# Two-layer encoder block with latent, forgetting-gate and memory attention

A Trainium2 kernel in Tile, and a series of changes to it. Each change is traced through the code, then its result is given.

For each of two layers, `layer` projects the input into chunks and gates kept in the DRAM tiles `cd` and `gd`, then prepares memory, rope and low-rank data through generators and forget-gate data in `forget`. `attn` walks the units of memory, forgetting and latent attention: each unit issues its scores and softmax, advances the background generators it is given (`sg`, and `pj` for memory and forgetting units), and runs the value product of an earlier unit. TensorE forms products and transposes in PSUM, ScalarE and VectorE split results into high and low parts, and GpSimd does bias and normalisation work. Most 128 by 1024 operands share SBUF tag `u` with 30 slots, while weights and smaller tiles use tags `w` and `x`. Tracked accesses to tiles order the engines and DMAs, and a slot passes on once the last reader of its tile has finished.

## The inputs

The reference program's inputs, by name, type and shape:

~~~text
x_prompt: float32 [1, 1024, 1024]
x_sample: float32 [8, 16, 1024]
cache_mla_latent: float32 [2, 8, 512, 256]
cache_mla_krope: float32 [2, 8, 512, 64]
cache_fox_k: float32 [2, 8, 512, 4, 64]
cache_fox_v: float32 [2, 8, 512, 4, 64]
cache_fox_logf: float32 [2, 8, 512, 4]
cache_mem_k: float32 [2, 8, 256, 4, 64]
cache_mem_v: float32 [2, 8, 256, 4, 64]
mem_prompt: float32 [1, 256, 1024]
w_in: float32 [2, 1024, 2756]
b_fox_f: float32 [2, 4]
mla_q_norm: float32 [2, 384]
mla_kv_norm: float32 [2, 256]
w_uq: float32 [2, 384, 768]
w_ukv: float32 [2, 256, 1024]
w_mem_kv: float32 [2, 1024, 512]
w_out: float32 [2, 1024, 1024]
ln_g: float32 [2, 1024]
ln_b: float32 [2, 1024]
~~~

## The kernel

This version passes the check below. Parts that the changes do not touch are left out, as marked.

~~~python
from contextlib import ExitStack
import numpy as np
import concourse.bass as bass
import concourse.tile as tile
from concourse import mybir
from concourse._compat import with_exitstack
F32 = mybir.dt.float32
F32R = mybir.dt.float32r
AF = mybir.ActivationFunctionType
ALU = mybir.AluOpType
AX = mybir.AxisListType.X
P = 128
D = 1024
L = 2
NT = 8
NB = 8
TS = 16
PAST = 512
NMEM = 256
RQ = 384
RKV = 256
EPS = 1e-6
MLA_SCALE = float((128 + 64) ** -0.5)
S64 = 0.125
ALPHA = float((2 * L) ** 0.25)
BIG = 1e30
C_Q, C_KV, C_KR, C_GM = 0, 384, 640, 704
C_FQ, C_FK, C_FV, C_FL, C_GF = 1216, 1472, 1728, 1984, 1988
C_MQ, C_GE = 2244, 2500
U_SLOTS = 30
W_SLOTS = 4
X_SLOTS = 12
P_SLOTS = 5
T_SLOTS = 2
PD = 1
ORD = (0, 1, 2, 3, 4, 5, 8, 6, 7)
DRAIN = 4
PERM = 1
PERF = 1
PER = 1
PERT = 8
SKIP = 4
ST_BUFS = 4
XST_BUFS = 4
G_BUFS = 2
TH_BUFS = 3
SPR_BUFS = 3
QV_BUFS = 2
LAGM = 1
LAGF = 1
LAGA = 1
RPOOL = (1, 3, 5, 7)
JF = (2, 3, 1, 0)
JA = (0, 2, 1, 3)
PAIRS = ("cq01", "cq2kv0", "kv1kf", "fk", "fv", "mq", "fq", "gf", "gm0", "gm1", "ge")
CHUNKS = {"cq01": (0, 1), "cq2kv0": (2, 3), "kv1kf": (4, 5), "fk": (6, 7), "fv": (8, 9), "mq": (10, 11), "fq": (12, 13)}
GATES = {"gm0": (0, 1), "gm1": (2, 3), "gf": (4, 5), "ge": (6, 7)}
class Enc:
    def __init__(self, tc, ctx, ins, outs):
# ... lines 60 to 63 left out
        pool = lambda name, bufs, **kw: ctx.enter_context(tc.tile_pool(name=name, bufs=bufs, **kw))
# ... lines 65 to 79 left out
    def nm(self, s):
        self.n += 1
        return f"{s}_{self.n}"
    def u(self, shape, dt=F32, name="u"):
        return self.up.tile(shape, dt, tag="u", name=self.nm(name))
    def w(self, shape, dt=F32, name="w"):
        return self.wp.tile(shape, dt, tag="w", name=self.nm(name))
    def x(self, shape, dt=F32, name="x"):
        return self.xp.tile(shape, dt, tag="x", name=self.nm(name))
    def pw(self, shape, dt=F32, name="pw"):
        return self.sp.tile(shape, dt, tag="pw", bufs=P_SLOTS, name=self.nm(name))
    def ptw(self, shape=(P, 2, 512), dt=F32R, name="ptw"):
        return self.sp.tile(list(shape), dt, tag="ptw", bufs=T_SLOTS, name=self.nm(name))
    def st(self, shape, dt=F32, name="st"):
        return self.sp.tile(shape, dt, tag="st", bufs=ST_BUFS, name=self.nm(name))
    def xst(self, shape, dt=F32, name="xst"):
        return self.sp.tile(shape, dt, tag="xst", bufs=XST_BUFS, name=self.nm(name))
    def g(self, shape, dt=F32, name="g"):
        return self.sp.tile(shape, dt, tag="g", bufs=G_BUFS, name=self.nm(name))
    def th(self, shape, dt=F32, name="th"):
        return self.sp.tile(shape, dt, tag="th", bufs=TH_BUFS, name=self.nm(name))
    def col(self, w=1, name="col"):
        return self.sp.tile([P, w], F32, tag=f"col{w}", bufs=4, name=self.nm(name))
    def xcol(self, w=1, name="xcol"):
        return self.sp.tile([P, w], F32, tag=f"xcol{w}", bufs=4, name=self.nm(name))
    def pss(self):
        return self.ps_s.tile([P, 512], F32, tag="s", name=self.nm("pss"))
    def pst(self):
        return self.ps_t.tile([P, 512], F32, tag="t", name=self.nm("pst"))
    def pso(self):
        return self.ps_o.tile([P, 256], F32, tag="o", name=self.nm("pso"))
    def psx(self):
        return self.ps_x.tile([P, 512], F32, tag="x", name=self.nm("psx"))
    def psj(self):
        return self.psw()[:, 0:256]
    def psw(self):
        return self.pss() if self.bg else self.psx()
    def load(self, dst, src):
        self.nc.sync.dma_start(dst, src)
    def store(self, dst, src):
        self.nc.sync.dma_start(dst, src)
    def f(self, ap):
        return ap.bitcast(F32)
    def split(self, hi, lo, ps, scale=None):
        nc = self.nc
        if scale is None:
            nc.scalar.copy(hi, ps)
            nc.vector.tensor_tensor(lo, ps, self.f(hi), op=ALU.subtract)
        else:
            nc.scalar.activation(hi, ps, AF.Copy if isinstance(scale, float) else AF.Identity, scale=scale)
            nc.vector.scalar_tensor_tensor(lo, ps, scale, self.f(hi), op0=ALU.mult, op1=ALU.subtract)
    def wsplit(self, hi, lo, raw):
# ... lines 132 to 134 left out
        (self.nc.vector if dve else self.nc.gpsimd).tensor_tensor(lo, raw, self.f(hi), op=ALU.subtract)
    def mm3(self, ps, pairs, first=True, last=True):
        n = len(pairs)
        for x, ((ah, al), (bh, bl)) in enumerate(pairs):
# ... lines 139 to 141 left out
    def mm(self, ps, lhsT, rhs, start=True, stop=True):
        self.nc.tensor.matmul(ps, lhsT, rhs, start=start, stop=stop)
    def tr(self, out, in_):
        k = in_.shape[0]
        self.nc.tensor.transpose(out, in_, self.ident[:k, :k])
    def consts(self):
        nc, i = self.nc, self.i
        c = lambda shape, name: self.cst.tile(shape, F32, name=name)
# ... lines 150 to 162 left out
    def xop(self):
        return [(self.u([P, 2, 512], F32R, "xh"), self.u([P, 2, 512], F32R, "xl")) for _ in range(2)]
    def xraw(self):
        return [self.x([P, 512], name="xr") for _ in range(4)]
    def xkeep(self):
        t = [self.w([P, 2, 512], name="xk") for _ in range(2)]
        return [t[k // 2][:, k % 2, :] for k in range(4)]
# ... lines 170 to 178 left out
    def pe(self):
        return self.sp.tile([P, 512], F32, tag="spr", bufs=SPR_BUFS, name=self.nm("pe"))
# ... lines 181 to 235 left out
    def project(self, l, X, XS):
# ... lines 237 to 241 left out
        T = self.wsums(raws)
        def prod(ps, B, A):
            self.mm3(ps, [((B[0][:, k, :], B[1][:, k, :]), tuple(t[:, k % 2, :] for t in X(A)[k // 2])) for k in range(4)])
        def part(ps, B, a):
            xs = XS()
            self.mm3(ps, [(tuple(t[:, a * 4 + k, :] for t in xs), (B[0][:, k, :], B[1][:, k, :])) for k in range(4)], a == 0, a == 1)
        for n, name in enumerate(PAIRS):
            if n:
                T = self.wsums(raws)
# ... lines 251 to 286 left out
            B0, B1 = N0, N1
    def cout(self, name, chunk, half, a, b, t=None):
        nc = self.nc
        t = self.x([P, 512], name="co") if t is None else t
# ... lines 291 to 301 left out
    def sout(self, l, name, ps):
        nc, o = self.nc, self.o
        sx = self.sx
        if name == "cq01":
            self.h8 = self.sp.tile([P, 384], F32, tag="qv", bufs=QV_BUFS, name=self.nm("h8"))
# ... lines 307 to 339 left out
    def norm8(self, l):
# ... lines 341 to 353 left out
        self.cqs = self.sp.tile([P, 3, P], F32, tag="qv", bufs=QV_BUFS, name=self.nm("cqs"))
# ... lines 355 to 370 left out
    def mem_prep(self, l):
        nc = self.nc
        M = []
        for a in range(2):
            raw = self.pw([P, 4, 256], name="memx")
            self.load(raw, self.i["mem_t"][a])
            for b in range(2):
                hi, lo = self.x([P, 2, 256], F32R, "mxh"), self.x([P, 2, 256], F32R, "mxl")
                self.split(hi, lo, raw[:, 2 * b:2 * b + 2, :])
                M.append((hi, lo))
        def raws(src):
            out = []
            for a in range(2):
# ... lines 384 to 387 left out
        W = self.wprep(raws(self.i["w_mk"][l]))
        yield
        def proj(ps, t, W):
            self.mm3(ps, [(tuple(m[:, k % 2, t * P:(t + 1) * P] for m in M[k // 2]), W[k])
                          for k in range(8)])
        KH = [self.x([P, 2, 256], F32R, "mkh") for _ in range(2)]
        KL = [self.x([P, 2, 256], F32R, "mkl") for _ in range(2)]
        V = [self.x([P, 4, P], F32R, "mv") for _ in range(2)]
        r = raws(self.i["w_mv"][l])
        for t in range(2):
            ps = self.psj()
            proj(ps, t, W)
            s = self.sp.tile([P, 4, 2, 64], F32, tag="spr", bufs=SPR_BUFS, name=self.nm("kd"))
# ... lines 401 to 410 left out
        W = self.wprep(r)
# ... lines 412 to 422 left out
    def twice(self, chunk, e, dst):
        for a in range(2):
            self.load(dst[a * 64:a * 64 + 64], self.cd[chunk][e * 64:e * 64 + 64, :])
    def qhead(self, chunk, e, scale):
        t = self.u([P, D], name="qraw")
        self.twice(chunk, e, t)
        q = self.u([P, D], F32R, "q")
        self.nc.scalar.activation(q, t, AF.Copy, scale=scale)
        b = slice(64 - e * 64, 128 - e * 64)
        self.nc.vector.scalar_tensor_tensor(q[b], t[b], scale, self.f(q[b]), op0=ALU.mult, op1=ALU.subtract)
        return q
    def gate(self, c, j, r=slice(0, P)):
        g = self.g([P, 256])
        self.load(g[r], self.gd[c][r, j * 256:(j + 1) * 256])
        return g
    def norm(self, p, sm, col):
        rs = col()
        self.nc.vector.reciprocal(rs, sm)
        self.nc.gpsimd.tensor_scalar(p, p, rs, 1.0, op0=ALU.mult, op1=ALU.mult)
    def xsoft(self, pss, p, n):
        self.soft(pss, p, n, self.xcol, [(0, 512), (512, 640)] if n == 640 else None)
    def cuts(self, n):
        m = n if n <= 512 else (512 if n != 640 else 320)
        return [(0, m)] + ([(m, n)] if m < n else [])
    def soft(self, pss, p, n, col=None, cut=None):
        nc = self.nc
        col = col or self.col
# ... lines 450 to 461 left out
        self.norm(p[:, :n], sm[:, one], col)
    def soft_bias(self, pss, p, n, col=None):
        nc = self.nc
        col = col or self.col
# ... lines 466 to 472 left out
    def pv(self, Ps, nks, mmf):
        nkb = max(nks)
        both = min(nks)
        order = [0] + list(range(both, nkb)) + list(range(1, both))
        for g in range(0, nkb, 2):
            ps = self.pst()
            pieces = []
            c = 0
            for kb in order[g:g + 2]:
                qs = [x for x in range(2) if kb < nks[x]]
                for x in qs:
                    self.tr(ps[:, c + (x - qs[0]) * P:c + (x - qs[0] + 1) * P], Ps[x][:, kb * P:(kb + 1) * P])
                w = len(qs) * P
                if both > 1:
                    pieces.append((kb, slice(c, c + w), slice(qs[0] * P, 256), kb == 0, kb == order[-1]))
                else:
                    pieces += [(kb, slice(c + (x - qs[0]) * P, c + (x - qs[0] + 1) * P), slice(x * P, (x + 1) * P),
                                kb == 0, kb == nks[x] - 1) for x in qs]
                c += w
            pt = self.ptw()
            self.split(pt[:, 0, :c], pt[:, 1, :c], ps[:, :c])
            for kb, cs, qc, first, last in pieces:
                mmf(pt, cs, kb, qc, first, last)
    def pv64(self, po, v, pt, cs, qc, first, last, thin):
        h, l = pt[:, 0, cs], pt[:, 1, cs]
        if thin:
            self.mm(po[0:64, qc], v[:, 0:64], h, first, False)
            self.mm(po[0:64, qc], v[:, 64:128], h, False, False)
            self.mm(po[0:64, qc], v[:, 0:64], l, False, last)
        elif first:
            self.mm(po[:, qc], v, h, True, False)
            self.mm(po[0:64, qc], v[:, 0:64], l, False, False)
        else:
            self.mm(po[0:64, qc], v[:, 0:64], l, False, False)
            self.mm(po[:, qc], v, h, False, last)
    def o64(self, ps, c, e, j, thin=False):
        nc = self.nc
        r = slice(e * 64, e * 64 + 64)
        g = self.gate(c, j, r)
        t = self.th([P, 256])
        if thin:
            nc.vector.tensor_tensor(t[r], ps[0:64, :], g[r], op=ALU.mult)
        else:
            nc.scalar.copy(t[64:128, :], ps[64:128, :])
            nc.vector.tensor_tensor(t[0:64, :], ps[0:64, :], t[64:128, :], op=ALU.add)
            nc.vector.tensor_tensor(t[r], t[0:64, :], g[r], op=ALU.mult)
        self.store(self.md[j][r, c, :], t[r])
    def mem_attn(self, q, KV, h):
        nc = self.nc
        KH, KL, V = KV
        e = h % 2
        for j in range(4):
            ps = self.pss()
            pr = self.pw([P, 2, 256], name="pm")
            nmx, sm = self.col(2), self.col(2)
            for x in range(2):
                tk = slice((2 * j + x) * P, (2 * j + x + 1) * P)
                s = ps[:, x * 256:(x + 1) * 256]
                self.mm(s, q[:, tk], KH[e][:, h // 2, :], True, False)
                self.mm(s, q[:, tk], KL[e][:, h // 2, :], False, True)
            nc.vector.tensor_reduce(nmx, ps.rearrange("p (x k) -> p x k", x=2), axis=AX, op=ALU.max, negate=True)
            for x in range(2):
                nc.scalar.activation(pr[:, x, :], ps[:, x * 256:(x + 1) * 256], AF.Exp, bias=nmx[:, x:x + 1], accum_out=sm[:, x:x + 1])
            rs = self.col(2)
            nc.vector.reciprocal(rs, sm)
            for x in range(2):
                nc.gpsimd.tensor_scalar(pr[:, x, :], pr[:, x, :], rs[:, x:x + 1], 1.0, op0=ALU.mult, op1=ALU.mult)
            def later(j=j, pr=pr):
                po = self.pso()
                def f(pt, cs, kb, qc, first, last):
                    self.pv64(po, V[kb][:, h, :], pt, cs, qc, first, last, False)
                self.pv([pr[:, 0, :], pr[:, 1, :]], (2, 2), f)
                self.o64(po, 6 + h // 2, e, j)
            yield later
    def fox_kv(self, l, p):
        nc = self.nc
        K = []
        for e in range(2):
            t = self.w([P, D], name="fkr")
            self.twice(6 + p, e, t)
            hi, lo = self.u([P, D], F32R, "fkh"), self.u([P, D], F32R, "fkl")
            nc.scalar.copy(hi, t)
            nc.vector.tensor_tensor(lo, t, self.f(hi), op=ALU.subtract)
            K.append((hi, lo))
            yield
        t = self.u([P, D], name="fvr")
        self.load(t, self.cd[8 + p])
        V = [self.x([P, 2, 2, P], F32R, "fv") for _ in range(4)]
        for g in range(2):
            pt = self.pst()
            for a in range(4):
                kb = g * 4 + a
                self.tr(pt[:, a * P:(a + 1) * P], t[:, kb * P:(kb + 1) * P])
            for b in range(2):
                src = pt[:, b * 256:b * 256 + 256].rearrange("p (k e d) -> p k e d", k=2, e=2)
                v = V[g * 2 + b]
                self.split(v[:, :, :, 0:64], v[:, :, :, 64:128], src)
            yield
        self.fkv = K, V
    def fox_attn(self, q, KV, h, ckb, ncq):
        nc = self.nc
        K, V = KV
        e = h % 2
        for j in JF:
            pr = []
            for x in range(2):
                i = 2 * j + x
                n = (i + 1) * P
                tk = slice(i * P, (i + 1) * P)
                p = self.pw([P, D], name="pf")
                nc.gpsimd.tensor_scalar(p[:, :n], ckb[:, :n], 1.0, ncq[:, h, i:i + 1], op0=ALU.mult, op1=ALU.add)
                nc.gpsimd.affine_select(p[:, n - P:n], p[:, n - P:n], pattern=[[-1, P]], compare_op=ALU.is_ge,
                                        fill=BIG, base=0, channel_multiplier=1)
                pss = []
                for a in range(0, n, 512):
                    b = min(n, a + 512)
                    ps = self.pss()
                    self.mm(ps[:, :b - a], q[:, tk], K[e][0][:, a:b], True, False)
                    self.mm(ps[:, :b - a], q[:, tk], K[e][1][:, a:b], False, True)
                    pss.append(ps)
                self.soft_bias(pss, p, n)
                pr.append(p)
            def later(j=j, pr=pr):
                po = self.pso()
                def f(pt, cs, kb, qc, first, last):
                    self.pv64(po, V[kb // 2][:, kb % 2, e, :], pt, cs, qc, first, last, j == 0)
                self.pv(pr, (2 * j + 1, 2 * j + 2), f)
                self.o64(po, 4 + h // 2, e, j, j == 0)
            yield later
    def forget(self, l):
        nc = self.nc
        bf = self.sp.tile([P, 4], F32, tag="bf", bufs=1, name=self.nm("bf"))
        self.load(bf, self.i["b_fox_f"][l:l + 1, :].partition_broadcast(P))
        sm = self.xst([P, 5, 9, 4], name="lf")
        x, ax, uu, w, t = (sm[:, n] for n in range(5))
        nc.vector.tensor_tensor(x, self.early[:, :, 0:4], bf.unsqueeze(1).broadcast_to([P, 9, 4]), op=ALU.add)
        nc.vector.scalar_tensor_tensor(ax, x, -1.0, x, op0=ALU.mult, op1=ALU.min)
        nc.scalar.activation(uu, ax, AF.Exp)
        nc.vector.tensor_scalar(w, uu, 2.0, None, op0=ALU.add)
        nc.vector.reciprocal(w, w)
        nc.vector.tensor_tensor(uu, uu, w, op=ALU.mult)
        nc.vector.tensor_tensor(w, uu, uu, op=ALU.mult)
        nc.vector.tensor_scalar(t, w, 2.0 / 17, None, op0=ALU.mult)
        for k in range(15, 1, -2):
            nc.vector.scalar_tensor_tensor(t, t, 2.0 / k, w, op0=ALU.add, op1=ALU.mult)
        nc.vector.scalar_tensor_tensor(t, t, 2.0, uu, op0=ALU.add, op1=ALU.mult)
        nc.vector.scalar_tensor_tensor(x, x, 0.0, t, op0=ALU.min, op1=ALU.subtract)
        self.store(self.o["p_logf"][l, 0].rearrange("(i p) h -> p i h", p=P), x[:, 0:8, :])
        self.store(self.o["s_logf"][l].rearrange("b t h -> (b t) h"), x[:, 8, :])
        self.store(self.lsd, x[:, 8, :])
        ex = self.xst([P, 8, 4], name="lex")
        nc.gpsimd.memset(ex[:, 0, :], 0.0)
        for i in range(1, 8):
            nc.gpsimd.tensor_tensor(ex[:, i, :], ex[:, i - 1, :], x[:, i - 1, :], op=ALU.add)
        ps = self.psj()
        v = ps[:, 0:32].rearrange("p (i h) -> p i h", i=8)
        self.mm(v, self.tri, x[:, 0:8, :], True, False)
        self.mm(v, self.ones, ex, False, True)
        cum = self.sp.tile([P, 4, 8], F32, tag="cum", bufs=1, name=self.nm("cum"))
        ncq = self.sp.tile([P, 4, 8], F32, tag="ncq", bufs=1, name=self.nm("ncq"))
        vt = ps[:, 0:32].rearrange("p (i h) -> p h i", i=8)
        nc.scalar.copy(cum, vt)
        nc.vector.tensor_scalar(ncq, cum, -1.0, None, op0=ALU.mult)
        pt = self.pst()
        self.tr(pt[0:32, 0:P], cum.rearrange("p h i -> p (h i)"))
        s = self.st([32, P])
        nc.scalar.copy(s, pt[0:32, 0:P])
        self.store(self.ckd.rearrange("h (i t) -> (h i) t", t=P), s)
        return ncq
    def ckb(self, h):
        t = self.u([P, D], name="ckb")
        self.load(t, self.ckd[h:h + 1, :].partition_broadcast(P))
        return t
    def rope(self, dst, src, i, nh, eng):
        c = self.cos[:, i, :].unsqueeze(1).broadcast_to([P, nh, 32])
        s = self.sin[:, i, :].unsqueeze(1).broadcast_to([P, nh, 32])
        t = [self.sp.tile([P, 4, 32], F32, tag="th", bufs=TH_BUFS, name=self.nm("rt"))[:, :nh, :] for _ in range(2)]
        x1, x2 = src[:, :, 0:32], src[:, :, 32:64]
        eng.tensor_tensor(t[0], x2, s, op=ALU.mult)
        eng.tensor_tensor(t[1], x2, c, op=ALU.mult)
# ... lines 653 to 655 left out
        eng.tensor_tensor(dst[:, :, 32:64], dst[:, :, 32:64], t[1], op=ALU.add)
    def rstd(self, ss, n):
        self.nc.gpsimd.tensor_scalar(ss, ss, 1.0 / n, EPS, op0=ALU.mult, op1=ALU.add)
        self.nc.gpsimd.tensor_tensor(ss, ss, self.mhalf, op=ALU.pow)
    def early_rows(self, l):
# ... lines 661 to 665 left out
        kr = self.u([P, 8, 2, 64], name="kr")
        kr8 = self.st([P, 1, 2, 64], name="kr8")
        for g in range(2):
            pt = self.pst()
            for a in range(4):
                self.tr(pt[:, a * P:(a + 1) * P], t[:, (g * 4 + a) * P:(g * 4 + a + 1) * P])
            nc.scalar.copy(early[:, g * 4:g * 4 + 4, :], pt.rearrange("p (a c) -> p a c", a=4)[:, :, 0:96])
        yield
        for dst, r in ((kr, slice(0, 8)), (kr8, slice(8, 9))):
            n = r.stop - r.start
            tmp = self.pw([P, 2, 8, 32], name="rt")[:, :, 0:n]
# ... lines 677 to 683 left out
            nc.vector.tensor_tensor(k1, k1, tmp[:, 0], op=ALU.subtract)
            nc.vector.tensor_tensor(k2, k2, tmp[:, 1], op=ALU.add)
            nc.gpsimd.tensor_copy(dst[:, :, 1, :], dst[:, :, 0, :])
        self.store(o["p_kr"][l, 0].rearrange("(a p) r -> p a r", p=P), kr[:, :, 0, :])
        self.store(o["s_kr"][l].rearrange("b t r -> (b t) r"), kr8[:, 0, 0, :])
        yield
        KR = self.kr = self.u([P, D], F32R, "krh"), self.u([P, D], F32R, "krl")
        for g in range(2):
            pt = self.pst()
            for a in range(4):
                self.tr(pt[:, a * P:(a + 1) * P], kr[:, g * 4 + a].rearrange("p a d -> p (a d)"))
            self.split(KR[0][:, g * 512:g * 512 + 512], KR[1][:, g * 512:g * 512 + 512], pt)
        pt = self.pst()
        self.tr(pt[:, 0:P], kr8.rearrange("p o a d -> p (o a d)"))
        nc.scalar.copy(self.krt, pt[:, 0:P])
        yield
    def lowrank(self, l):
        nc = self.nc
        raws, sq = [], []
        for c in (3, 4, 0, 1, 2):
            t = self.u([P, D], name="lr")
            self.load(t, self.cd[c])
            raws.append((c, t))
        for c, t in raws:
            q = self.u([P, D], name="sq")
            nc.scalar.activation(q, t, AF.Square)
            if c not in (0, 3):
                nc.gpsimd.tensor_tensor(sq[-1], sq[-1], q, op=ALU.add)
            else:
                sq.append(q)
        yield
        rs = []
        for q, n in zip(sq, (RKV, RQ)):
            r = self.u([P, D], name="rs")
            for c in (slice(0, 512), slice(512, D)):
                ps = self.psw()
                self.mm(ps, self.ones, q[:, c])
                nc.vector.tensor_scalar(r[:, c], ps, 1.0 / n, EPS, op0=ALU.mult, op1=ALU.add)
                nc.gpsimd.tensor_tensor(r[:, c], r[:, c], self.mhalf.broadcast_to([P, 512]), op=ALU.pow)
            rs.append(r)
            yield
        out = {}
        for c, t in raws:
            kv = c > 2
            nc.vector.scalar_tensor_tensor(t, t, self.ng[:, c:c + 1], rs[0 if kv else 1], op0=ALU.mult, op1=ALU.mult)
            if kv:
                self.store(self.o["p_lat"][l, c - 3], t)
            hi, lo = self.u([P, D], F32R, "lrh"), self.u([P, D], F32R, "lrl")
            nc.scalar.copy(hi, t)
            nc.gpsimd.tensor_tensor(lo, t, self.f(hi), op=ALU.subtract)
            out[c] = hi, lo
            yield
        self.lr = [out[c] for c in range(3)], [out[c] for c in (3, 4)]
    def qrope(self, l, CQ):
        nc = self.nc
        raw = self.w([P, 3, 256], name="raw")
        self.load(raw, self.i["w_uqr"][l])
        hi = self.w([P, 3, 256], F32R, "wh")
        lo = self.w([P, 3, 256], F32R, "wl")
        self.wsplit(hi, lo, raw)
        QR = [self.u([P, D], F32R, "qr") for _ in range(4)]
        pt = None
        for i in range(8):
            ps = self.psj()
            self.mm3(ps, [(tuple(t[:, i * P:(i + 1) * P] for t in CQ[k]), (hi[:, k, :], lo[:, k, :])) for k in range(3)])
            q = self.qturn(ps, i, self.st)
            if i % 2 == 0:
                pt = self.pst()
            v = pt.rearrange("p (g t) -> p g t", g=2)
            for g in range(2):
                self.tr(v[:, g, (i % 2) * P:(i % 2 + 1) * P], q[:, 2 * g:2 * g + 2, :].rearrange("p h c -> p (h c)"))
            if i % 2 == 1:
                c = slice((i // 2) * 256, (i // 2 + 1) * 256)
                for h in range(4):
                    e, g = h % 2, h // 2
                    a, b = slice(e * 64, e * 64 + 64), slice(64 - e * 64, 128 - e * 64)
                    self.split(QR[h][a, c], QR[h][b, c], v[a, g, :], scale=MLA_SCALE)
                yield
        self.qr = QR
# ... lines 763 to 768 left out
    def s_qrope(self, l, dst):
        w = self.w([P, 3, 256], name="wr")
        self.load(w, self.i["w_uqr"][l])
        ps = self.psj()
        for k in range(3):
            self.mm(ps, self.cqs[:, k, :], w[:, k, :], k == 0, k == 2)
        q = self.qturn(ps, 8, self.st)
        yield
        pt = self.pst()
        for g in range(2):
            self.tr(pt[:, g * P:(g + 1) * P], q[:, 2 * g:2 * g + 2, :].rearrange("p h c -> p (h c)"))
        Q = self.pw([P, 4, 2, 64], name="qrs")
        self.nc.gpsimd.memset(Q, 0.0)
        for h in range(4):
            e, g = h % 2, h // 2
            src = pt[e * 64:e * 64 + 64, g * P:(g + 1) * P].rearrange("p (a b t) -> p a b t", b=2, t=TS)
            for b in range(2):
                self.nc.scalar.activation(Q[b * 64:b * 64 + 64, :, b, h * TS:(h + 1) * TS], src[:, :, b, :], AF.Copy, scale=MLA_SCALE)
        self.store(dst, Q.rearrange("p a b r -> p a (b r)"))
        yield
    def qput(self, q, h, src, scale=1.0):
        self.nc.scalar.activation(q[:, :, :, h * TS:(h + 1) * TS], src.rearrange("p (a b t) -> p a b t", b=2, t=TS), AF.Copy, scale=scale)
    def qlat(self, l, dst):
        nc = self.nc
        QL = self.pw([P, 2, 4, 2, 64], name="ql")
        for h in range(4):
            raw = self.w([P, 5, P], name="wl")
            self.load(raw[:, 0:3, :], self.i["w_uqn"][l, h])
            self.load(raw[:, 3:5, :], self.i["w_ukt"][l, h])
            ps = self.psj()
            for k in range(3):
                self.mm(ps[:, 0:P], raw[:, k, :], self.cqs[:, k, :], k == 0, k == 2)
            qn = self.st([P, P], name="qn")
            nc.scalar.activation(qn, ps[:, 0:P], AF.Copy, scale=MLA_SCALE)
            yield
            ps = self.psj()
            for c in range(2):
                self.mm(ps[:, c * P:(c + 1) * P], raw[:, 3 + c, :], qn)
            for c in range(2):
                self.qput(QL[:, c], h, ps[:, c * P:(c + 1) * P])
            yield
        self.store(dst, QL.rearrange("p c a b r -> p c a (b r)"))
    def mla_v(self, l, LT, p):
        nc = self.nc
        raw = self.w([P, 2, 2, P], name="raw")
        self.load(raw, self.i["w_ukv_v"][l, p])
        wt = self.w([P, 2, 2, 256], F32R, "wv")
        self.wsplit(wt[:, 0], wt[:, 1], raw.rearrange("p k h c -> p k (h c)"))
        V = [(self.u([P, 4, 2, P], F32R, "vh"), self.u([P, 4, 2, P], F32R, "vl")) for _ in range(2)]
        for i in range(8):
            ps = self.psj()
            self.mm3(ps, [(tuple(t[:, i * P:(i + 1) * P] for t in LT[c]), (wt[:, 0, c, :], wt[:, 1, c, :])) for c in range(2)])
            self.split(V[i // 4][0][:, i % 4], V[i // 4][1][:, i % 4], ps.rearrange("p (h d) -> p h d", h=2))
            if i % 2:
                yield V
    def wmla(self, src, l, h, k):
        raw = self.w([P, k, P], name="raw")
        self.load(raw, self.i[src][l, h])
# ... lines 827 to 829 left out
    def mla_x(self, src, l, X, h, scale=None):
        k = len(X)
        wt = self.wmla(src, l, h, k)
        T = (self.u([P, D], F32R, "xnh"), self.u([P, D], F32R, "xnl"))
        for c in (slice(0, 512), slice(512, D)):
            ps = self.psw()
            self.mm3(ps, [((wt[:, 0, x, :], wt[:, 1, x, :]), tuple(t[:, c] for t in X[x])) for x in range(k)])
            self.split(T[0][:, c], T[1][:, c], ps, scale=scale)
            yield T
    def mla_attn(self, Q, K, QR, KR, V, h):
        nc = self.nc
        e = h % 2
        for j in JA:
# ... lines 843 to 862 left out
            def later(j=j, pr=pr):
                po = self.pso()
                def f(pt, cs, kb, qc, first, last):
                    vh, vl = (t[:, kb % 4, e, :] for t in V[kb // 4])
                    self.mm(po[:, qc], vh, pt[:, 0, cs], first, False)
                    self.mm(po[:, qc], vh, pt[:, 1, cs], False, False)
                    self.mm(po[:, qc], vl, pt[:, 0, cs], False, last)
                self.pv(pr, (2 * j + 1, 2 * j + 2), f)
                g = self.gate(h, j)
                nc.vector.tensor_tensor(g, po, g, op=ALU.mult)
                self.store(self.md[j][:, h, :], g)
            yield later
    def spr(self, dt=F32):
        return self.sp.tile([P, 640], dt, tag="spr", bufs=SPR_BUFS, name=self.nm("spr"))
    def mask(self, kind, p):
        t = self.xst([P, P], name="msk")
        self.load(t, self.i["k_msk"][:, kind, p, :])
        return t
    def s_256(self, src, name):
        t = self.x([P, 2, 256], name=name)
        self.load(t, src)
        return t
    def s_q(self, kind, n, p):
        t = self.sp.tile([P, 3, P], F32, tag="qv", bufs=QV_BUFS, name=self.nm("qv"))
        self.load(t[:, :n], self.qd[kind][:, :n, p])
        return t
    def s_row(self, b, c):
        return slice(b * 64 + c * 32, b * 64 + c * 32 + 32)
# ... lines 891 to 908 left out
    def s_scores_new(self, o, q, new, kr):
        for c in range(3):
            self.mm(o, q[:, c, :], new[:, c * P:(c + 1) * P] if c < 2 else kr, c == 0, c == 2)
    def s_pairs(self, load, scores, nk, src, new, heads, out):
        nkb = 2 * nk + (new is not None)
        w = P if heads else 256
        K = load(0)
        yield
        for p in range(4):
            pr = scores(p, K)
            V = [[self.s_256(src(2 * p + b, a), "vraw") for a in range(nk)] for b in range(2)]
            if p < 3:
                K = load(p + 1)
# ... lines 922 to 966 left out
    def s_mem(self, l):
        kv = lambda n, b, a: self.i[n][l, b, a]
        ot = self.sx[:, 0, :].rearrange("p (c t) -> p c t", c=2)
        def load(p):
            return [[self.s_256(kv("mem_kt", 2 * p + b, 0), "kT")] for b in range(2)], self.s_q(0, 2, p)
# ... lines 972 to 978 left out
        return self.s_pairs(load, scores, 1, lambda b, a: kv("mem_v", b, a), None, True, lambda p, pt: self.s_diag(pt, ot, p))
    def s_cum(self, l):
        nc = self.nc
        lc = self.x([P, 4, 8, 4], name="lc")
        self.load(lc, self.i["fox_logf"][l])
        ln = self.xst([TS, 8, 4], name="lnw")
        self.load(ln, self.lsd.rearrange("(b t) h -> t b h", t=TS))
        ex = self.x([P, 4, 8, 4], name="lcx")
        nc.gpsimd.tensor_copy(ex[:, 0], lc[:, 0])
        for k in range(1, 4):
            nc.gpsimd.tensor_tensor(ex[:, k], ex[:, k - 1], lc[:, k], op=ALU.add)
        ps = self.pss()
        pn = self.pss()
        v = lambda t: t.rearrange("p b h -> p (b h)")
        for k in range(4):
            o = ps[0:32, k * P:(k + 1) * P]
            self.mm(o, v(lc[:, k]), self.tri, True, k == 0)
            if k:
                self.mm(o, v(ex[:, k - 1]), self.ones, False, True)
        o = pn[0:32, 0:TS]
        self.mm(o, v(ln), self.tri[0:TS, 0:TS], True, False)
        self.mm(o, v(ex[:, 3]), self.ones[:, 0:TS], False, True)
        s = self.spr()
        nc.scalar.copy(s[0:32, 0:512], ps[0:32, :])
        nc.scalar.copy(s[0:32, 512:528], o)
        self.store(self.cumd, s[0:32, 0:528])
# ... lines 1005 to 1010 left out
    def s_fox(self, l):
        nc = self.nc
        cq = self.sp.tile([P, 4], F32, tag="scq", bufs=1, name=self.nm("scq"))
# ... lines 1014 to 1019 left out
        def load(p):
            K = [[self.s_256(kv("fox_kt", 2 * p + b, a), "kT") for a in range(2)] for b in range(2)]
            ck = self.x([P, 512], name="sck")
            cn = self.xst([P, TS], name="scn")
            src = self.cumd[8 * p:8 * p + 8, :]
            row = lambda a, b: bass.AP(tensor=src.tensor, offset=src.offset + a, ap=[[528, 8], [0, TS], [1, b - a]])
            self.load(ck, row(0, 512))
            self.load(cn, row(512, 528))
            return K, self.s_q(1, 2, p), ck, cn, self.mask(1, p)
# ... lines 1029 to 1042 left out
    def s_mla(self, l):
        nc = self.nc
        A = self.sx
        OL = self.u([P, 2, 4, P], name="ol")
        lat = lambda n, b, a: self.i[n][l, b, a]
        self.ol = OL
        def load(p):
            KR = self.x([P, 512], name="krs")
            self.load(KR, self.i["mla_krt"][l, p])
            K = [[self.s_256(lat("mla_kt", 2 * p + b, a), "kT") for a in range(2)] for b in range(2)]
            return K, KR, self.s_q(2, 3, p), self.mask(0, p)
# ... lines 1054 to 1068 left out
    def s_mla_out(self, l):
        nc = self.nc
        OL = self.ol
# ... lines 1072 to 1127 left out
    def tail(self, WO, start, ready, after, fill):
        nc = self.nc
        lg, lb, prep = start
        def outtile(i, hi, lo, x):
            bs, mv, r = self.col(12), self.col(2), self.col()
            half = [slice(0, 512), slice(512, D)]
            for a, c in enumerate(half):
                ps = self.pss()
                self.mm3(ps, [((hi[:, e, :], lo[:, e, :]), tuple(t[:, c] for t in WO[e])) for e in range(8)])
                nc.vector.scalar_tensor_tensor(x[:, c], x[:, c], ALPHA, ps, op0=ALU.mult, op1=ALU.add)
                nc.vector.bn_stats(bs[:, a * 6:a * 6 + 6], x[:, c])
            nc.vector.bn_aggr(mv, bs)
            nc.gpsimd.tensor_scalar(r, mv[:, 1:2], EPS, None, op0=ALU.add)
            nc.gpsimd.tensor_tensor(r, r, self.mhalf, op=ALU.pow)
            for c in half:
                nc.vector.scalar_tensor_tensor(x[:, c], x[:, c], mv[:, 0:1], lg[:, c], op0=ALU.subtract, op1=ALU.mult)
            for c in half:
                nc.vector.scalar_tensor_tensor(x[:, c], x[:, c], r, lb[:, c], op0=ALU.mult, op1=ALU.add)
            after(i, x)
        for x, i in enumerate(ORD):
            fill(x >= DRAIN)
            while len(ready) < min(9, x + 1 + PD):
                ready.append(prep(ORD[len(ready)]))
            outtile(i, *ready[x])
    def layer(self, l, X, XS, xin, after):
        nc = self.nc
        d = lambda shape, name, dt=F32: self.dr.tile(shape, dt, name=self.nm(name))
        self.l = l
        self.fvd = d([P, 256], "fvd")
        self.cd = [d([P, D], "cd") for _ in range(14)]
        self.gd = [d([P, D], "gd") for _ in range(8)]
        self.md = [d([P, 8, 256], "md") for _ in range(4)]
        self.qd = [d([P, 3, 4, P], "qd") for _ in range(3)]
        self.fnd = d([P, 256], "fnd")
        self.lsd = d([P, 4], "lsd")
        self.ckd = d([4, D], "ckd")
        self.cumd = d([32, 528], "cumd")
        self.gtd = d([P, 8, P], "gtd")
        self.bg, self.stage = True, 0
        self.wdve = 2
        self.sx = self.sp.tile([P, 3, 256], F32, tag="sx", bufs=1, name=self.nm("sx"))
        self.ng = self.sp.tile([P, 5], F32, tag="ng", bufs=1, name=self.nm("ng"))
        self.load(self.ng, self.i["norm_g"][l])
        self.project(l, X, XS)
        def attn(units, lag, *fills):
            last = []
            for later in units:
                for fill, per in fills:
                    for _ in range(per):
                        next(fill, None)
                if len(last) == lag:
                    last.pop(0)()
                last.append(later)
            for later in last:
                later()
        def drain(g):
            for _ in g:
                pass
        H4 = self.u([P, 2, 512], name="h4")
        self.otm = H4[:, 0, :].rearrange("p (c t) -> p c t", c=4)
        self.otf = H4[:, 1, :].rearrange("p (c t) -> p c t", c=4)
        self.krt = H4[:, 0, RQ:512]
        mp, er, lr = self.mem_prep(l), self.early_rows(l), self.lowrank(l)
        ql = self.qlat(l, self.qd[2][:, 0:2])
        qr = self.s_qrope(l, self.qd[2][:, 2])
        next(mp)
        QM = [self.qhead(10, 0, S64)]
        next(lr)
        next(mp)
        next(er)
        QM += [self.qhead(10 + h // 2, h % 2, S64) for h in range(1, 4)]
        drain(mp)
        next(er)
        next(qr)
        next(ql)
        next(ql)
        next(qr)
        for _ in range(2):
            next(lr)
            next(ql)
        next(er)
        drain(ql)
        ncq = self.forget(l)
        self.s_cum(l)
        drain(er)
        drain(lr)
        drain(qr)
        CQ, LT = self.lr
        KR = self.kr
        Q, K, V, kv = [None] * 4, [None] * 4, [None] * 2, [None] * 2
        def proj():
            for _ in range(SKIP):
                yield
            for x, _ in enumerate(self.fox_kv(l, 0)):
                yield
            kv[0] = self.fkv
            for h in range(4):
                for Q[h] in self.mla_x("w_uqn", l, CQ, h, MLA_SCALE):
                    yield
            for _ in self.qrope(l, CQ):
                yield
            for V[0] in self.mla_v(l, LT, 0):
                yield
            for K[0] in self.mla_x("w_ukn", l, LT, 0):
                yield
        def memu():
            for h in range(4):
                yield from self.mem_attn(QM[h], self.mkv, h)
        pj = proj()
        sg = self.sample(l)
        attn(memu(), LAGM, (pj, 1), (sg, PERM))
        self.stage = 1
        for p in range(2):
            if p:
                drain(self.fox_kv(l, 1))
                kv[1] = self.fkv
            while kv[0] is None:
                next(pj)
            QF = [self.qhead(12 + p, e, -S64) for e in range(2)]
            def foxu():
                for e in range(2):
                    h = 2 * p + e
                    yield from self.fox_attn(QF[e], kv[p], h, self.ckb(h), ncq)
            attn(foxu(), LAGF, (pj, 1), (sg, PERF))
        drain(pj)
        QR = self.qr
        self.stage = 2
        WO, start, ready = [], [], []
        wo = self.wout(l, WO)
        def mlau():
            for h in range(4):
                if h == 2:
                    for V[1] in self.mla_v(l, LT, 1):
                        pass
                for x, later in enumerate(self.mla_attn(Q[h], K[h], QR[h], KR, V[h // 2], h)):
                    if x == 1 and h < 3:
                        for K[h + 1] in self.mla_x("w_ukn", l, LT, h + 1):
                            pass
                    if h == 3 or h == 2 and x == 2:
                        next(wo)
                    yield later
        attn(mlau(), LAGA, (sg, PER))
        def fill(all=False):
            for _ in range(1000 if all else PERT):
                next(sg, None)
        start.extend(self.tail_start(l, xin))
        self.tail(WO, start, ready, after, fill)
    def main(self):
        i, o = self.i, self.o
        xs = i["x_sample"]
        yd = [self.dr.tile([P, D], F32, name=self.nm("yd")) for _ in range(9)]
# ... lines 1279 to 1281 left out
        A = {}
# ... lines 1283 to 1294 left out
        lo = self.u([P, 8, P], F32R, "xsl")
        self.split(hi, lo, t)
        self.layer(0, lambda b: A[b], lambda: (hi, lo), x0, self.after0(yd))
        X = self.X1
        self.layer(1, lambda b: X[b], lambda: X["s"], lambda t: yd[t], self.after1)
    def after0(self, yd):
        r, X = {}, {}
        self.X1 = X
        def after(t, y):
            self.store(yd[t], y)
            if t == 8:
                X["s"] = self.xsample(y)
# ... lines 1307 to 1338 left out
    def keys(a):
        l, b, t, _ = a.shape
        return a.reshape(l, b, t // 256, 256, 2, P).transpose(0, 1, 2, 5, 4, 3)
    def vals(a):
        l, b, t, _ = a.shape
        return a.reshape(l, b, t // 256, 2, P, 256).transpose(0, 1, 2, 4, 3, 5)
    def rows(w, kn):
        l, k, n = w.shape
        return w.reshape(l, k // (kn * P), kn, P, n).transpose(0, 1, 3, 2, 4)
# ... lines 1348 to 1375 left out
_OUTS = [("yp", (1, 1024, 1024)), ("ys", (8, 16, 1024)),
# ... lines 1377 to 1405 left out
def tile_kernel(ctx, tc, ins, outs):
    Enc(tc, ctx, ins, outs).main()
def kernel(**inputs):
# ... lines 1409 to 1415 left out
    for n, a in given.items():
        arrays[f"in_{n}_dram"] = a
        ins[n] = nc.dram_tensor(f"in_{n}_dram", a.shape, mybir.dt.from_np(a.dtype), kind="ExternalInput").ap()
    for x, (n, shape) in enumerate(_OUTS):
        outs[n] = nc.dram_tensor(f"out_{x}_dram", shape, F32, kind="ExternalOutput").ap()
# ... lines 1421 to 1430 left out
~~~

## The check

Each version is built for the chip and then run in the instruction-level simulator with its race detector on. The run must end, and the outputs must be finite and agree with the reference within bounds. A version can fail by a data race (a PSUM bank conflict among them), a semaphore race, a deadlock, NaN or inf, wrong values, a read of memory that it has not written, or a refusal by the build. The simulator fills memory that was never written with NaN and refuses most reads of bytes that still belong to an earlier tile. Tile gives a tile its slot at its first write; tiles of one tag take their slots in the order in which the code first writes them, while other ready work may be reordered; a deadlock over slots is found when the kernel is built.

## Change 1, to the kernel above

~~~diff
--- before.py
+++ after.py
@@ -39,7 +39,7 @@
 PERF = 1
 PER = 1
 PERT = 8
-SKIP = 4
+SKIP = 2
 ST_BUFS = 4
 XST_BUFS = 4
 G_BUFS = 2
@@ -557,16 +557,14 @@
             yield
         t = self.u([P, D], name="fvr")
         self.load(t, self.cd[8 + p])
-        V = [self.x([P, 2, 2, P], F32R, "fv") for _ in range(4)]
+        V = [self.u([P, 4, 2, P], F32R, "fv") for _ in range(2)]
         for g in range(2):
             pt = self.pst()
             for a in range(4):
                 kb = g * 4 + a
                 self.tr(pt[:, a * P:(a + 1) * P], t[:, kb * P:(kb + 1) * P])
-            for b in range(2):
-                src = pt[:, b * 256:b * 256 + 256].rearrange("p (k e d) -> p k e d", k=2, e=2)
-                v = V[g * 2 + b]
-                self.split(v[:, :, :, 0:64], v[:, :, :, 64:128], src)
+            src = pt.rearrange("p (k e d) -> p k e d", k=4, e=2)
+            self.split(V[g][:, :, :, 0:64], V[g][:, :, :, 64:128], src)
             yield
         self.fkv = K, V
     def fox_attn(self, q, KV, h, ckb, ncq):
@@ -595,7 +593,7 @@
             def later(j=j, pr=pr):
                 po = self.pso()
                 def f(pt, cs, kb, qc, first, last):
-                    self.pv64(po, V[kb // 2][:, kb % 2, e, :], pt, cs, qc, first, last, j == 0)
+                    self.pv64(po, V[kb // 4][:, kb % 4, e, :], pt, cs, qc, first, last, j == 0)
                 self.pv(pr, (2 * j + 1, 2 * j + 2), f)
                 self.o64(po, 4 + h // 2, e, j, j == 0)
             yield later
@@ -712,16 +710,28 @@
             else:
                 sq.append(q)
         yield
+        ps = self.psw()
+        for a in range(2):
+            for i in range(8):
+                k = (a * 8 + i) * TS
+                self.mm(ps[:, k:k + TS], sq[a][:, i * P:(i + 1) * P], self.ones[:, 0:TS])
+        ss = self.col(16)
+        v = ps[:, 0:256].rearrange("p (n t) -> p n t", t=TS)[:, :, 0]
+        for a, n in enumerate((RKV, RQ)):
+            nc.vector.tensor_scalar(ss[:, a * 8:a * 8 + 8], v[:, a * 8:a * 8 + 8], 1.0 / n, EPS, op0=ALU.mult, op1=ALU.add)
+        nc.gpsimd.tensor_tensor(ss, ss, self.mhalf.broadcast_to([P, 16]), op=ALU.pow)
+        yield
+        pt = self.pst()
+        self.tr(pt[0:16, 0:P], ss)
+        s = self.st([16, P])
+        nc.scalar.copy(s, pt[0:16, 0:P])
+        self.store(self.rsd.rearrange("a (i t) -> (a i) t", t=P), s)
         rs = []
-        for q, n in zip(sq, (RKV, RQ)):
+        for a in range(2):
             r = self.u([P, D], name="rs")
-            for c in (slice(0, 512), slice(512, D)):
-                ps = self.psw()
-                self.mm(ps, self.ones, q[:, c])
-                nc.vector.tensor_scalar(r[:, c], ps, 1.0 / n, EPS, op0=ALU.mult, op1=ALU.add)
-                nc.gpsimd.tensor_tensor(r[:, c], r[:, c], self.mhalf.broadcast_to([P, 512]), op=ALU.pow)
+            self.load(r, self.rsd[a:a + 1, :].partition_broadcast(P))
             rs.append(r)
-            yield
+        yield
         out = {}
         for c, t in raws:
             kv = c > 2
@@ -1161,6 +1171,7 @@
         self.fnd = d([P, 256], "fnd")
         self.lsd = d([P, 4], "lsd")
         self.ckd = d([4, D], "ckd")
+        self.rsd = d([2, D], "rsd")
         self.cumd = d([32, 528], "cumd")
         self.gtd = d([P, 8, P], "gtd")
         self.bg, self.stage = True, 0
@@ -1191,26 +1202,24 @@
         ql = self.qlat(l, self.qd[2][:, 0:2])
         qr = self.s_qrope(l, self.qd[2][:, 2])
         next(mp)
+        next(er)
+        next(lr)
         QM = [self.qhead(10, 0, S64)]
+        ncq = self.forget(l)
+        next(mp)
         next(lr)
-        next(mp)
         next(er)
         QM += [self.qhead(10 + h // 2, h % 2, S64) for h in range(1, 4)]
+        next(lr)
         drain(mp)
-        next(er)
+        self.s_cum(l)
         next(qr)
         next(ql)
         next(ql)
         next(qr)
-        for _ in range(2):
-            next(lr)
-            next(ql)
-        next(er)
-        drain(ql)
-        ncq = self.forget(l)
-        self.s_cum(l)
         drain(er)
         drain(lr)
+        drain(ql)
         drain(qr)
         CQ, LT = self.lr
         KR = self.kr
@@ -1226,10 +1235,6 @@
                     yield
             for _ in self.qrope(l, CQ):
                 yield
-            for V[0] in self.mla_v(l, LT, 0):
-                yield
-            for K[0] in self.mla_x("w_ukn", l, LT, 0):
-                yield
         def memu():
             for h in range(4):
                 yield from self.mem_attn(QM[h], self.mkv, h)
@@ -1239,10 +1244,11 @@
         self.stage = 1
         for p in range(2):
             if p:
-                drain(self.fox_kv(l, 1))
+                for _ in self.fox_kv(l, 1):
+                    next(sg, None)
                 kv[1] = self.fkv
             while kv[0] is None:
-                next(pj)
+                next(pj, None)
             QF = [self.qhead(12 + p, e, -S64) for e in range(2)]
             def foxu():
                 for e in range(2):
@@ -1250,6 +1256,10 @@
                     yield from self.fox_attn(QF[e], kv[p], h, self.ckb(h), ncq)
             attn(foxu(), LAGF, (pj, 1), (sg, PERF))
         drain(pj)
+        for V[0] in self.mla_v(l, LT, 0):
+            pass
+        for K[0] in self.mla_x("w_ukn", l, LT, 0):
+            pass
         QR = self.qr
         self.stage = 2
         WO, start, ready = [], [], []
~~~

The change moves fox `V` to tag `u`, computes `lowrank` rstd per token through `rsd`, advances `forget` and `s_cum`, and defers the first MLA `V` and `K`. Two things are to be checked: whether each partition-broadcast row of `rsd` carries its tokens' rstd in order, and whether the `u` tiles live when `qrope` writes `QR` fit in `U_SLOTS`.

In `lowrank`, block `i` of statistic `a` sums into group `a * 8 + i` of `ps`, one token per partition. `v` takes one column per group, the transpose makes it row `a * 8 + i`, and `"a (i t) -> (a i) t"` stores that row from `rsd[a, i * 128]` on. Token order holds.

`proj` spends 2 calls on `SKIP`, 4 on `fox_kv` and 8 on `mla_x`, so the last two of 16 memory units run `qrope` for `i` 0 to 3. Tag `u` then holds `H4` 1, `KR` 2, `CQ` 6, `LT` 4, `Q` 8, fox `K` 4 and `V` 2: 27 of 30. `QR[3]` makes 31.

Fox `K` and `V` wait for `fox_attn`, whose `QF` tiles follow `QR[3]` in tag `u`. `CQ` waits for `i` 4 to 7, whose `psj` tiles (tag `s`, `self.bg` being True) follow the first fox scores, which read `QF`. `Q`, `KR` and `LT` serve the phase after `drain(pj)`, `H4` the sample branch. `QR[3]` waits for readers of `QF`, and `QF` queues behind `QR[3]`: the build deadlocks.

Verdict: it deadlocks.

Result: the version deadlocked.

~~~text
DeadlockException: Deadlock detected!
Tile raw_1346_5531 (needed by I-5532, InstDMACopy from kernel.py::118) is waiting for a slot of tag 'w' of pool 'wp' (bufs=4); all of that tag's slots are held by fkr_1134_4718, fkr_1139_4748, wh_846_3629, wl_847_3630.
Tile pst_889_3799 (needed by I-3800, InstMatmult from kernel.py::146) is waiting for a slot of tag 't' of pool 'ps_t' (bufs=2); all of that tag's slots are held by pst_857_3658, pst_880_3753.
Tile g_967_4105 (needed by I-4106, InstDMACopy from kernel.py::118) is waiting for a slot of tag 'g' of pool 'sp' (bufs=2); all of that tag's slots are held by g_891_3811, g_896_3831.
[cut]
~~~

## Change 2, to the kernel above

~~~diff
--- before.py
+++ after.py
@@ -39,7 +39,7 @@
 PERF = 1
 PER = 1
 PERT = 8
-SKIP = 4
+SKIP = 2
 ST_BUFS = 4
 XST_BUFS = 4
 G_BUFS = 2
@@ -557,16 +557,14 @@
             yield
         t = self.u([P, D], name="fvr")
         self.load(t, self.cd[8 + p])
-        V = [self.x([P, 2, 2, P], F32R, "fv") for _ in range(4)]
+        V = [self.u([P, 4, 2, P], F32R, "fv") for _ in range(2)]
         for g in range(2):
             pt = self.pst()
             for a in range(4):
                 kb = g * 4 + a
                 self.tr(pt[:, a * P:(a + 1) * P], t[:, kb * P:(kb + 1) * P])
-            for b in range(2):
-                src = pt[:, b * 256:b * 256 + 256].rearrange("p (k e d) -> p k e d", k=2, e=2)
-                v = V[g * 2 + b]
-                self.split(v[:, :, :, 0:64], v[:, :, :, 64:128], src)
+            src = pt.rearrange("p (k e d) -> p k e d", k=4, e=2)
+            self.split(V[g][:, :, :, 0:64], V[g][:, :, :, 64:128], src)
             yield
         self.fkv = K, V
     def fox_attn(self, q, KV, h, ckb, ncq):
@@ -595,7 +593,7 @@
             def later(j=j, pr=pr):
                 po = self.pso()
                 def f(pt, cs, kb, qc, first, last):
-                    self.pv64(po, V[kb // 2][:, kb % 2, e, :], pt, cs, qc, first, last, j == 0)
+                    self.pv64(po, V[kb // 4][:, kb % 4, e, :], pt, cs, qc, first, last, j == 0)
                 self.pv(pr, (2 * j + 1, 2 * j + 2), f)
                 self.o64(po, 4 + h // 2, e, j, j == 0)
             yield later
@@ -712,16 +710,28 @@
             else:
                 sq.append(q)
         yield
+        ps = self.psw()
+        for a in range(2):
+            for i in range(8):
+                k = (a * 8 + i) * TS
+                self.mm(ps[:, k:k + TS], sq[a][:, i * P:(i + 1) * P], self.ones[:, 0:TS])
+        ss = self.col(16)
+        v = ps[:, 0:256].rearrange("p (n t) -> p n t", t=TS)[:, :, 0]
+        for a, n in enumerate((RKV, RQ)):
+            nc.vector.tensor_scalar(ss[:, a * 8:a * 8 + 8], v[:, a * 8:a * 8 + 8], 1.0 / n, EPS, op0=ALU.mult, op1=ALU.add)
+        nc.gpsimd.tensor_tensor(ss, ss, self.mhalf.broadcast_to([P, 16]), op=ALU.pow)
+        yield
+        pt = self.pst()
+        self.tr(pt[0:16, 0:P], ss)
+        s = self.st([16, P])
+        nc.scalar.copy(s, pt[0:16, 0:P])
+        self.store(self.rsd.rearrange("a (i t) -> (a i) t", t=P), s)
         rs = []
-        for q, n in zip(sq, (RKV, RQ)):
+        for a in range(2):
             r = self.u([P, D], name="rs")
-            for c in (slice(0, 512), slice(512, D)):
-                ps = self.psw()
-                self.mm(ps, self.ones, q[:, c])
-                nc.vector.tensor_scalar(r[:, c], ps, 1.0 / n, EPS, op0=ALU.mult, op1=ALU.add)
-                nc.gpsimd.tensor_tensor(r[:, c], r[:, c], self.mhalf.broadcast_to([P, 512]), op=ALU.pow)
+            self.load(r, self.rsd[a:a + 1, :].partition_broadcast(P))
             rs.append(r)
-            yield
+        yield
         out = {}
         for c, t in raws:
             kv = c > 2
@@ -1161,6 +1171,7 @@
         self.fnd = d([P, 256], "fnd")
         self.lsd = d([P, 4], "lsd")
         self.ckd = d([4, D], "ckd")
+        self.rsd = d([2, D], "rsd")
         self.cumd = d([32, 528], "cumd")
         self.gtd = d([P, 8, P], "gtd")
         self.bg, self.stage = True, 0
@@ -1191,26 +1202,24 @@
         ql = self.qlat(l, self.qd[2][:, 0:2])
         qr = self.s_qrope(l, self.qd[2][:, 2])
         next(mp)
+        next(er)
+        next(lr)
         QM = [self.qhead(10, 0, S64)]
+        ncq = self.forget(l)
+        next(mp)
         next(lr)
-        next(mp)
         next(er)
         QM += [self.qhead(10 + h // 2, h % 2, S64) for h in range(1, 4)]
+        next(lr)
         drain(mp)
-        next(er)
+        self.s_cum(l)
         next(qr)
         next(ql)
         next(ql)
         next(qr)
-        for _ in range(2):
-            next(lr)
-            next(ql)
-        next(er)
-        drain(ql)
-        ncq = self.forget(l)
-        self.s_cum(l)
         drain(er)
         drain(lr)
+        drain(ql)
         drain(qr)
         CQ, LT = self.lr
         KR = self.kr
@@ -1225,10 +1234,6 @@
                 for Q[h] in self.mla_x("w_uqn", l, CQ, h, MLA_SCALE):
                     yield
             for _ in self.qrope(l, CQ):
-                yield
-            for V[0] in self.mla_v(l, LT, 0):
-                yield
-            for K[0] in self.mla_x("w_ukn", l, LT, 0):
                 yield
         def memu():
             for h in range(4):
@@ -1250,6 +1255,10 @@
                     yield from self.fox_attn(QF[e], kv[p], h, self.ckb(h), ncq)
             attn(foxu(), LAGF, (pj, 1), (sg, PERF))
         drain(pj)
+        for V[0] in self.mla_v(l, LT, 0):
+            pass
+        for K[0] in self.mla_x("w_ukn", l, LT, 0):
+            pass
         QR = self.qr
         self.stage = 2
         WO, start, ready = [], [], []
~~~

The change puts fox `V` in tag `u`, routes `lowrank` rstd through `rsd`, reorders the preparation generators, and builds the first MLA `V` and `K` after `drain(pj)`. Two things are to be checked: whether `QR` can get its `u` slots while `CQ`, `Q` and the fox `K` and `V` are held, and whether `forget` reads `early` only after all its rows are written.

Calls of `proj` go 2 to `SKIP`, 4 to `fox_kv` and 8 to `mla_x`. Memory units 15 and 16 therefore write `qrope`'s blocks `i` 0 to 3, ahead of every `QF` tile. By then tag `u` keeps fox `K` 4 and `V` 2, `CQ` 6, `LT` 4, `Q` 8, `KR` 2 and `H4` 1, 27 in all. `QR[0]` to `QR[2]` fill the 30 slots, and `QR[3]` finds none.

`CQ` is free after `i` 7, but the `psj` tile for `i` 4 (tag `s`, as `layer` sets `self.bg` True) comes after the first fox unit's `pss` tiles, whose scores read `QF`. `qhead` takes `QF` from tag `u`, behind `QR[3]`, so fox `K` and `V` stay held too. `LT`, `Q` and `KR` are read after `drain(pj)`, `H4` by the sample branch. The circle closes and the build deadlocks.

`forget` stands after the first `next(er)`, which runs both copies into `early[:, g * 4:g * 4 + 4, :]`, rows 0 to 7; tracked accesses put its read behind them. The write of row 8 is in a part left out.

Verdict: it deadlocks.

Result: the version deadlocked.

~~~text
DeadlockException: Deadlock detected!
Tile raw_1343_5502 (needed by I-5503, InstDMACopy from kernel.py::118) is waiting for a slot of tag 'w' of pool 'wp' (bufs=4); all of that tag's slots are held by fkr_1134_4718, fkr_1137_4725, wh_846_3629, wl_847_3630.
Tile pst_889_3799 (needed by I-3800, InstMatmult from kernel.py::146) is waiting for a slot of tag 't' of pool 'ps_t' (bufs=2); all of that tag's slots are held by pst_857_3658, pst_880_3753.
Tile g_967_4105 (needed by I-4106, InstDMACopy from kernel.py::118) is waiting for a slot of tag 'g' of pool 'sp' (bufs=2); all of that tag's slots are held by g_891_3811, g_896_3831.
[cut]
~~~

## Change 3, to the kernel above

~~~diff
--- before.py
+++ after.py
@@ -39,7 +39,7 @@
 PERF = 1
 PER = 1
 PERT = 8
-SKIP = 4
+SKIP = 2
 ST_BUFS = 4
 XST_BUFS = 4
 G_BUFS = 2
@@ -557,16 +557,14 @@
             yield
         t = self.u([P, D], name="fvr")
         self.load(t, self.cd[8 + p])
-        V = [self.x([P, 2, 2, P], F32R, "fv") for _ in range(4)]
+        V = [self.u([P, 4, 2, P], F32R, "fv") for _ in range(2)]
         for g in range(2):
             pt = self.pst()
             for a in range(4):
                 kb = g * 4 + a
                 self.tr(pt[:, a * P:(a + 1) * P], t[:, kb * P:(kb + 1) * P])
-            for b in range(2):
-                src = pt[:, b * 256:b * 256 + 256].rearrange("p (k e d) -> p k e d", k=2, e=2)
-                v = V[g * 2 + b]
-                self.split(v[:, :, :, 0:64], v[:, :, :, 64:128], src)
+            src = pt.rearrange("p (k e d) -> p k e d", k=4, e=2)
+            self.split(V[g][:, :, :, 0:64], V[g][:, :, :, 64:128], src)
             yield
         self.fkv = K, V
     def fox_attn(self, q, KV, h, ckb, ncq):
@@ -595,7 +593,7 @@
             def later(j=j, pr=pr):
                 po = self.pso()
                 def f(pt, cs, kb, qc, first, last):
-                    self.pv64(po, V[kb // 2][:, kb % 2, e, :], pt, cs, qc, first, last, j == 0)
+                    self.pv64(po, V[kb // 4][:, kb % 4, e, :], pt, cs, qc, first, last, j == 0)
                 self.pv(pr, (2 * j + 1, 2 * j + 2), f)
                 self.o64(po, 4 + h // 2, e, j, j == 0)
             yield later
@@ -1161,6 +1159,7 @@
         self.fnd = d([P, 256], "fnd")
         self.lsd = d([P, 4], "lsd")
         self.ckd = d([4, D], "ckd")
+        self.rsd = d([2, D], "rsd")
         self.cumd = d([32, 528], "cumd")
         self.gtd = d([P, 8, P], "gtd")
         self.bg, self.stage = True, 0
@@ -1191,26 +1190,24 @@
         ql = self.qlat(l, self.qd[2][:, 0:2])
         qr = self.s_qrope(l, self.qd[2][:, 2])
         next(mp)
+        next(er)
+        next(lr)
         QM = [self.qhead(10, 0, S64)]
+        ncq = self.forget(l)
+        next(mp)
         next(lr)
-        next(mp)
         next(er)
         QM += [self.qhead(10 + h // 2, h % 2, S64) for h in range(1, 4)]
+        next(lr)
         drain(mp)
-        next(er)
+        self.s_cum(l)
         next(qr)
         next(ql)
         next(ql)
         next(qr)
-        for _ in range(2):
-            next(lr)
-            next(ql)
-        next(er)
-        drain(ql)
-        ncq = self.forget(l)
-        self.s_cum(l)
         drain(er)
         drain(lr)
+        drain(ql)
         drain(qr)
         CQ, LT = self.lr
         KR = self.kr
@@ -1218,18 +1215,14 @@
         def proj():
             for _ in range(SKIP):
                 yield
-            for x, _ in enumerate(self.fox_kv(l, 0)):
-                yield
-            kv[0] = self.fkv
             for h in range(4):
                 for Q[h] in self.mla_x("w_uqn", l, CQ, h, MLA_SCALE):
                     yield
             for _ in self.qrope(l, CQ):
                 yield
-            for V[0] in self.mla_v(l, LT, 0):
+            for _ in self.fox_kv(l, 0):
                 yield
-            for K[0] in self.mla_x("w_ukn", l, LT, 0):
-                yield
+            kv[0] = self.fkv
         def memu():
             for h in range(4):
                 yield from self.mem_attn(QM[h], self.mkv, h)
@@ -1239,10 +1232,11 @@
         self.stage = 1
         for p in range(2):
             if p:
-                drain(self.fox_kv(l, 1))
+                for _ in self.fox_kv(l, 1):
+                    next(sg, None)
                 kv[1] = self.fkv
             while kv[0] is None:
-                next(pj)
+                next(pj, None)
             QF = [self.qhead(12 + p, e, -S64) for e in range(2)]
             def foxu():
                 for e in range(2):
@@ -1250,6 +1244,10 @@
                     yield from self.fox_attn(QF[e], kv[p], h, self.ckb(h), ncq)
             attn(foxu(), LAGF, (pj, 1), (sg, PERF))
         drain(pj)
+        for V[0] in self.mla_v(l, LT, 0):
+            pass
+        for K[0] in self.mla_x("w_ukn", l, LT, 0):
+            pass
         QR = self.qr
         self.stage = 2
         WO, start, ready = [], [], []
~~~

The change moves fox `V` to tag `u`, runs the first `fox_kv` after `qrope`, reorders preparation, and defers the first MLA `V` and `K`. Two things are to be checked: whether `while kv[0] is None` ends with `kv[0]` set once `proj` is exhausted, and whether the `u` tiles live through `qrope`, `fox_kv` and `fox_attn` fit in `U_SLOTS`.

`proj` yields 2 times for `SKIP`, 8 for `mla_x`, 4 for `qrope` and 4 for `fox_kv`. The 16 memory units stop inside `fox_kv`, so `while kv[0] is None:` makes calls 17 and 18, and call 19 runs `kv[0] = self.fkv` and exhausts the generator. `next(pj, None)` absorbs that end, and the loop test then sees the pair.

While `qrope` writes, tag `u` holds `H4` 1, `KR` 2, `CQ` 6, `LT` 4, `Q` 8, `QR` 4 and at most four `QM` queries: 29 of 30. Every reader of `CQ` precedes `fox_kv` in the code, so its 6 slots return without any fox tile.

That leaves 19 beside `QM`; fox `K` 4, `fvr` 1 and `V` 2 make 26. In `fox_attn` `fvr` is gone: two `q` and one `ckb` on 25 make 28, and the short-lived `qraw` pair lifts that to 30. `fox_kv(l, 1)` reuses slots of the first pair, whose readers all stand earlier. The slots suffice.

Verdict: it passes the check.

Result: the version passed the check.

## Change 4, on top of change 3

~~~diff
--- before.py
+++ after.py
@@ -39,7 +39,7 @@
 PERF = 1
 PER = 1
 PERT = 8
-SKIP = 2
+SKIP = 4
 ST_BUFS = 4
 XST_BUFS = 4
 G_BUFS = 2
@@ -710,16 +710,28 @@
             else:
                 sq.append(q)
         yield
+        ps = self.psw()
+        for a in range(2):
+            for i in range(8):
+                k = (a * 8 + i) * TS
+                self.mm(ps[:, k:k + TS], sq[a][:, i * P:(i + 1) * P], self.ones[:, 0:TS])
+        ss = self.col(16)
+        v = ps[:, 0:256].rearrange("p (n t) -> p n t", t=TS)[:, :, 0]
+        for a, n in enumerate((RKV, RQ)):
+            nc.vector.tensor_scalar(ss[:, a * 8:a * 8 + 8], v[:, a * 8:a * 8 + 8], 1.0 / n, EPS, op0=ALU.mult, op1=ALU.add)
+        nc.gpsimd.tensor_tensor(ss, ss, self.mhalf.broadcast_to([P, 16]), op=ALU.pow)
+        yield
+        pt = self.pst()
+        self.tr(pt[0:16, 0:P], ss)
+        s = self.st([16, P])
+        nc.scalar.copy(s, pt[0:16, 0:P])
+        self.store(self.rsd.rearrange("a (i t) -> (a i) t", t=P), s)
         rs = []
-        for q, n in zip(sq, (RKV, RQ)):
+        for a in range(2):
             r = self.u([P, D], name="rs")
-            for c in (slice(0, 512), slice(512, D)):
-                ps = self.psw()
-                self.mm(ps, self.ones, q[:, c])
-                nc.vector.tensor_scalar(r[:, c], ps, 1.0 / n, EPS, op0=ALU.mult, op1=ALU.add)
-                nc.gpsimd.tensor_tensor(r[:, c], r[:, c], self.mhalf.broadcast_to([P, 512]), op=ALU.pow)
+            self.load(r, self.rsd[a:a + 1, :].partition_broadcast(P))
             rs.append(r)
-            yield
+        yield
         out = {}
         for c, t in raws:
             kv = c > 2
~~~

The change computes `lowrank` rstd as 16 per-token columns, transposes them and broadcasts them back through `rsd`, and sets `SKIP` to 4. Two things are to be checked: whether the sixteen `start=True` matmuls into one `ps` bank leave every column that `v` reads intact, and whether the store to `rsd` matches the row and token order of the loads into `r` and precedes them.

Each of the sixteen matmuls takes the defaults `start=True, stop=True` and writes its own 16 columns, from `k` = 0 to 240, of one 2 KiB bank. The Trainium skill's PSUM page states that a starting matmul clears the bank's written-bits and leaves the data; the bits only steer a later matmul, and no column gets a second one. `v` reads columns 0, 16, up to 240, all intact.

Group `a * 8 + i` is statistic `a`, token block `i`. `ss` holds `RKV` in columns 0 to 7 and `RQ` in 8 to 15; the transpose turns them into rows of `s`, and `"a (i t) -> (a i) t"` puts row `a * 8 + i` at `rsd[a, i * 128 + t]`. `rs[0 if kv else 1]` picks the matching row. The store precedes the loads in the code, and `rsd` is a tracked DRAM tile, so the loads wait for its completion.

With `SKIP = 4`, `qrope` ends on memory unit 16, and `while kv[0] is None:` sets `kv[0]` at call 21.

Verdict: it passes the check.

Result: the version passed the check.

## Change 5, on top of change 4

~~~diff
--- before.py
+++ after.py
@@ -39,7 +39,7 @@
 PERF = 1
 PER = 1
 PERT = 8
-SKIP = 4
+SKIP = 2
 ST_BUFS = 4
 XST_BUFS = 4
 G_BUFS = 2
@@ -1227,6 +1227,9 @@
         def proj():
             for _ in range(SKIP):
                 yield
+            for x, _ in enumerate(self.fox_kv(l, 0)):
+                yield
+            kv[0] = self.fkv
             for h in range(4):
                 for Q[h] in self.mla_x("w_uqn", l, CQ, h, MLA_SCALE):
                     yield
~~~

The change sets `SKIP` to 2 and makes `proj` also run `fox_kv(l, 0)` before the `mla_x` loop, keeping the later run. Two things are to be checked: whether `fox_attn` gets complete `K` and `V` when `kv[0]` is reassigned, and whether the `u` slots suffice for `QR` while the first run's `K` and `V` await their readers.

`foxu` evaluates `kv[p]` when a head begins, and `fox_attn` unpacks `K, V = KV` once. Calls 3 to 6 of `pj` run the first `fox_kv` and call 7 sets `kv[0]`. The second assignment falls on call 23, at the seventh fox unit, and head 1 begins at the fifth. Both heads take the complete first pair.

With `SKIP = 2`, calls 15 and 16 write `qrope` blocks 0 to 3 before any `QF` tile. Tag `u` then holds `H4` 1, `KR` 2, `CQ` 6, `LT` 4, `Q` 8 and the first run's `K` 4 and `V` 2: 27. Four `QR` tiles make 31 against `U_SLOTS = 30`, so `QR[3]` waits.

The first run's tiles are freed by `fox_attn`, which reads `QF`, and `QF` follows `QR[3]` in tag `u`. `CQ` is freed by block 7; from block 4 its `psj` tiles queue in tag `s`, `self.bg` being True, behind fox scores that read `QF`. `Q`, `KR`, `LT` and `H4` serve later work. No slot returns: the build deadlocks.

Verdict: it deadlocks.

Result: the version deadlocked.

~~~text
DeadlockException: Deadlock detected!
Tile fkr_1145_4750 (needed by I-4751, InstDMACopy from kernel.py::118) is waiting for a slot of tag 'w' of pool 'wp' (bufs=4); all of that tag's slots are held by fkr_1021_4284, fkr_979_4142, wh_846_3629, wl_847_3630.
Tile pst_889_3799 (needed by I-3800, InstMatmult from kernel.py::146) is waiting for a slot of tag 't' of pool 'ps_t' (bufs=2); all of that tag's slots are held by pst_857_3658, pst_880_3753.
Tile g_967_4105 (needed by I-4106, InstDMACopy from kernel.py::118) is waiting for a slot of tag 'g' of pool 'sp' (bufs=2); all of that tag's slots are held by g_891_3811, g_896_3831.
[cut]
~~~
